# A change to a kernel

A Trainium2 kernel in Tile. Each change is traced through the code before it is run; then its result is given, and at the end why.

## The inputs

From the reference program:

~~~python
D_MODEL = 2048
BATCH = 1
SEQ = 256
DEPTH = 2
A_WIDTH = D_MODEL // 2
A_HEADS = 8
A_HEAD_DIM = A_WIDTH // A_HEADS
GMLP_CHUNK = 128
B_WIDTH = D_MODEL // 2
B_HEAD_DIM = 128
B_HEADS = B_WIDTH // B_HEAD_DIM
HGRN_CHUNK = 64
C_HEAD_DIM = 128
C_HEADS = D_MODEL // C_HEAD_DIM
ATTN_BLOCK = 128
FFN_HIDDEN = ((8 * D_MODEL // 3 + 255) // 256) * 256
CONV_WIDTH = 3
RMS_EPS = 1e-6
N_AB = (DEPTH + 1) // 2
N_C = DEPTH // 2
AB_IN = 2 * A_WIDTH + 4 * B_WIDTH
C_IN = 4 * D_MODEL + C_HEADS
kernel_name = "hybrid_gmlp_hgrn2_fox_convffn"
_drawn_inputs = setup_inputs
def setup_inputs(seed: int = 0) -> dict:
    key = jax.random.key(seed)
    ks = jax.random.split(key, 20)
    f32 = jnp.float32
    def dense(k, shape, fan_in):
        return jax.random.normal(k, shape, f32) * (fan_in ** -0.5)
    def gain(k, shape):
        return 1.0 + 0.02 * jax.random.normal(k, shape, f32)
    def small(k, shape, s=0.02):
        return s * jax.random.normal(k, shape, f32)
    return {
        "x": jax.random.normal(ks[0], (BATCH, SEQ, D_MODEL), f32),
        "mix_norm": gain(ks[1], (DEPTH, D_MODEL)),
        "ab_w_in": dense(ks[2], (N_AB, D_MODEL, AB_IN), D_MODEL),
        "ab_sp_w": dense(ks[3], (N_AB, A_HEADS, GMLP_CHUNK, GMLP_CHUNK), GMLP_CHUNK),
        "ab_sp_b": small(ks[4], (N_AB, A_HEADS, GMLP_CHUNK)),
        "ab_v_norm": gain(ks[5], (N_AB, A_WIDTH)),
        "hgrn_gamma": small(ks[6], (DEPTH + 1, B_WIDTH)),
        "hgrn_o_norm": gain(ks[7], (N_AB, B_HEAD_DIM)),
        "ab_w_out": dense(ks[8], (N_AB, A_WIDTH + B_WIDTH, D_MODEL), A_WIDTH + B_WIDTH),
        "c_w_in": dense(ks[9], (N_C, D_MODEL, C_IN), D_MODEL),
        "c_b_f": small(ks[10], (N_C, C_HEADS), 0.1),
        "c_q_norm": gain(ks[11], (N_C, C_HEAD_DIM)),
        "c_k_norm": gain(ks[12], (N_C, C_HEAD_DIM)),
        "c_w_out": dense(ks[13], (N_C, D_MODEL, D_MODEL), D_MODEL),
        "ffn_norm": gain(ks[14], (DEPTH, D_MODEL)),
        "ffn_w_up": dense(ks[15], (DEPTH, D_MODEL, 2 * FFN_HIDDEN), D_MODEL),
        "ffn_conv_w": dense(ks[16], (DEPTH, CONV_WIDTH, 2 * FFN_HIDDEN), CONV_WIDTH),
        "ffn_conv_b": small(ks[17], (DEPTH, 2 * FFN_HIDDEN)),
        "ffn_w_down": dense(ks[18], (DEPTH, FFN_HIDDEN, D_MODEL), FFN_HIDDEN),
    }
def setup_inputs(seed=0):
    import zlib
    import numpy as np
    out = dict(_drawn_inputs(seed))
    spreads = {}
    factors = {'ab_sp_b': 5.729,
     'ab_v_norm': 7.688,
     'hgrn_gamma': 8.0,
     'hgrn_o_norm': 5.718,
     'c_b_f': 5.06,
     'c_q_norm': 8.0,
     'c_k_norm': 8.0,
     'ffn_norm': 2.862,
     'ffn_conv_b': 3.042}
    for name, (base, spread) in spreads.items():
        noise = np.random.default_rng([zlib.crc32(name.encode()), seed]).standard_normal(out[name].shape)
        drawn = base * np.exp(spread * noise) if base else spread * noise
        out[name] = __import__('jax').numpy.asarray(drawn.astype(out[name].dtype))
    for name, factor in factors.items():
        out[name] = (out[name] * factor).astype(out[name].dtype)
    return out
~~~

## The kernel

This version passes the check below. Parts that the changes do not touch are left out, as marked.

~~~python
import math
from contextlib import ExitStack
import concourse.bass as bass
import concourse.tile as tile
from concourse import mybir
from concourse._compat import with_exitstack
F32 = mybir.dt.float32
F32R = mybir.dt.float32r
U16 = mybir.dt.uint16
AF = mybir.ActivationFunctionType
ALU = mybir.AluOpType
AX = mybir.AxisListType
P = 128
S = 256
D = 2048
KT = D // P
NH = 8
CH = 16
HID = 5632
HT = HID // P
STEPS = ((3, 1), (3, 1), (3, 2), (2, 0))
BLK = 32
LAG = 6
FORGET = 4
PAIR = 5
WAIT = 4
PACE = 4
EPS = 1e-6
WARM = 8
FETCH = {0: (0, 1), 1: (1, 1), 2: (2, 2), 4: (4, 2), 6: (6, 2), 8: (8, 2), 10: (10, 2), 12: (12, 2), 14: (14, 2)}
LANE = 64
SMALL = 4
LEVELS = (64, 32, 16, 8, 4, 2, 1)
NL = len(LEVELS)
MCOLS = 2 * (NL + 1) * P
C_MIX, C_FFN, C_GAM = 0, 32, 64
C_ON, C_VN, C_QN, C_KN, C_BF = 88, 89, 97, 98, 99
C_CW = 100
C_CB = C_CW + 2 * 3 * 2 * HT
NPP = C_CB + 2 * 2 * HT
K_ID, K_TRI, K_CM, K_REV = 0, 128, 256, 384
NK = K_REV + P
LNEXP = "natural_log_exp_and_others"
TABLE = {AF.Ln: LNEXP, AF.Exp: LNEXP, AF.Sigmoid: "sigmoid_and_others",
         AF.Gelu: "gelu_and_others", AF.Silu: "silu_and_others"}
@with_exitstack
def tile_trunk(ctx: ExitStack, tc: tile.TileContext, x, pp_d, cst_d, mlev_d, msk_d,
               w_v, w_f, w_g, w_i, w_q, w_u, w_abo, w_cf, w_cqkv, w_cg, w_co, w_up, w_dn, spw_d, spb_d, out):
    nc = tc.nc
    V, SC, PE = nc.vector, nc.scalar, nc.tensor
    cp = ctx.enter_context(tc.tile_pool(name="cp", bufs=1))
    wp = ctx.enter_context(tc.tile_pool(name="wp", bufs=4))
    apool = ctx.enter_context(tc.tile_pool(name="ap", bufs=KT))
    tp = ctx.enter_context(tc.tile_pool(name="tp", bufs=2))
    pm = ctx.enter_context(tc.tile_pool(name="pm", bufs=4, space=bass.MemoryType.PSUM))
    count = [0]
    def nm(base):
        count[0] += 1
        return f"{base}_{count[0]}"
    xT = []
    xload = []
    for c0, n in ((0, 1), (1, 1), (2, 2), (4, 2), (6, 2), (8, 4), (12, 4)):
        t = cp.tile([P, n, S], F32, tag=f"x{c0}", name=f"x{c0}")
# ... lines 64 to 66 left out
    pp = cp.tile([P, -(-NPP // LANE) * LANE], F32, tag="pp", name="pp")
    cst = cp.tile([P, NK], F32, tag="cst", name="cst")
    ones = cp.tile([P, P], F32, tag="ones", name="ones")
    one1 = cp.tile([P, LANE], F32, tag="one1", name="one1")[:, 0:1]
# ... lines 71 to 76 left out
    def act(out_, in_, func, **kw):
        name = TABLE.get(func)
        if name is not None and name != epoch["set"]:
            ld = SC.preload_act_table_set(name)
            for o in epoch["ops"]:
                tc.add_manual_dep(ld.ins, o.ins.name, order, reason="table order")
            epoch.update(set=name, load=ld, ops=[ld])
        r = SC.activation(out_, in_, func, **kw)
        if name is not None:
            tc.add_manual_dep(r.ins, epoch["load"].ins.name, order, reason="table order")
            epoch["ops"].append(r)
        return r
    def view(ap, off, *dims):
        return bass.AP(ap.tensor, ap.offset + off, [list(ap.ap[0])] + [list(d) for d in dims])
    def back(ap):
        return view(ap, P - 1, (-1, P))
    def turned(ap):
        return view(ap, 0, (1, 2), (2, P))
    def bank():
        return psum["pool"].tile([P, 512], F32, tag="px", name=nm("px"), bufs=psum["banks"])
    def banks(stack, n):
        psum.update(pool=stack.enter_context(tc.tile_pool(name=nm("px"), bufs=1, space=bass.MemoryType.PSUM)), banks=n)
        return psum["pool"]
    psum = {}
    flight, queue = [], []
    steps = [0]
    def tick():
        steps[0] += 1
        while queue and len(flight) < depth[0]:
            flight.append(queue.pop(0))
        for g in list(flight):
            if next(g, flight) is flight:
                flight.remove(g)
    depth = [2]
    def start(g):
        if next(g, g) is not g:
            flight.append(g)
    warm = pm.tile([P, 512], F32, tag="pm", name="warm")
    for i in range(WARM):
        PE.matmul(warm[:, 0:P], ones, ones, start=True, stop=True)
    def drain():
        while flight or queue:
            tick()
    deep = {"pool": None, "turn": 0, "dma": None}
    def in_turn(r):
        if deep["dma"] is not None:
            tc.add_manual_dep(r.ins, deep["dma"].ins.name, order, reason="queue order")
        deep["dma"] = r
    def fetch_x(k):
        if k in FETCH:
            c0, n = FETCH[k]
            t, i, _ = part[c0]
            in_turn(nc.sync.dma_start(t[:, i:i + n], x[:, c0:c0 + n, :]))
    def three(n):
        deep["turn"] += 1
        wpool, pool, nw, ns = wp, wp, 4, 3
        if deep["pool"] is not None:
            if deep["more"] == 2 and deep["turn"] > 12 and deep["turn"] % 5 in (1, 3):
                wpool, pool, nw, ns = deep["pool"], deep["pool"], 2, 2
            elif deep["more"] == 1 and deep["turn"] % 4 == 3:
                pool, ns = deep["pool"], 1
        w = wpool.tile([P, n], F32, tag="w", name=nm("w"), bufs=nw)
        wh = pool.tile([P, n], F32R, tag="wh", name=nm("wh"), bufs=ns)
        wl = pool.tile([P, n], F32R, tag="wl", name=nm("wl"), bufs=ns)
        return w, wh, wl
    def halves(w, wh, wl):
        r = deep["wh"] = SC.activation(wh, w, AF.Copy)
        deep["wl"] = V.tensor_tensor(wl, w, wh.bitcast(F32), ALU.subtract)
        return r
    before = {}
    def in_order(what, r):
        if what in before:
            tc.add_manual_dep(r.ins, before[what].ins.name, order, reason="piece order")
        before[what] = r
    def weights(src, n, rows=None):
        w, wh, wl = three(n)
        in_order("w", nc.sync.dma_start(w if rows is None else w.rearrange("p (m c) -> p m c", m=rows), src))
        halves(w, wh, wl)
        for what in ("wh", "wl"):
            in_order(what, deep[what])
        return wh, wl
    def project_first(wsrc, norm, then):
        ps = [[pm.tile([P, 512], F32, tag="pm", name=nm("pm")) for _ in range(2)] for _ in range(2)]
        def piece(k, c, g, wh, wl, ks, T):
            for i in ks:
                a = norm.a[k + i]
                for j, (o, t) in enumerate(((0, wh), (0, wl), (S, wh))):
                    PE.matmul(ps[g][T], a[:, o + T * P:o + (T + 1) * P], t[:, i * 512:(i + 1) * 512],
                              start=k + i + j == 0, stop=k + i == KT - 1 and j == 2)
        for k in range(0, KT // 2, 2):
            w3 = [three(1024) for _ in range(2)]
            if k < SMALL:
# ... lines 169 to 182 left out
                for i in range(2):
                    for g in range(2):
                        for j, (o, t) in enumerate(((0, 1), (S, 1), (0, 2))):
                            for T in range(2):
                                PE.matmul(ps[g][T], norm.a[k + i][:, o + T * P:o + (T + 1) * P],
                                          w3[g][t][:, i * 512:(i + 1) * 512], start=k + i + j == 0, stop=False)
                continue
# ... lines 190 to 216 left out
    def project(wsrc, acts, chunks=(8, 8), k0=0, run=2, narrow=False, parts=None):
        ps = pm.tile([P, 512], F32, tag="pm", name=nm("pm"))
        nk = sum(chunks)
        done = 0
        for c in chunks:
# ... lines 222 to 225 left out
            for k1 in range(0, c, run):
                ks = range(k1, min(k1 + run, c))
                if narrow:
                    for k in ks:
                        for j, t in enumerate((wh, wh, wl)):
                            o = S if j == 1 else 0
                            PE.matmul(ps[:, 0:S], t[:, k * P:(k + 1) * P], acts[done + k][:, o:o + S],
                                      start=done + k + j == 0, stop=j == 2 and done + k == nk - 1)
                    continue
                for k in ks:
                    PE.matmul(ps, wh[:, k * P:(k + 1) * P], acts[done + k],
                              start=done + k == 0, stop=False, skip_group_check=True)
                for k in ks:
                    deep["last"] = PE.matmul(ps[:, S:2 * S], wl[:, k * P:(k + 1) * P], acts[done + k][:, 0:S],
                                             start=False, stop=done + k == nk - 1, skip_group_check=True)
            done += c
        return ps
    def project_tok(wsrc, norm, room=None):
        ps = [pm.tile([P, 512], F32, tag="pm", name=nm("pm")) for _ in range(2)]
        for k in range(0, KT, 2):
# ... lines 246 to 252 left out
            for T in range(2):
                for i in range(2):
# ... lines 255 to 258 left out
                    h, l = (t[:, i * 512:(i + 1) * 512] for t in (wh, wl))
                    PE.matmul(ps[T], ah, h, start=k + i == 0, stop=False)
                    PE.matmul(ps[T], ah, l, start=False, stop=False)
                    deep["last"] = PE.matmul(ps[T], al, h, start=False, stop=k + i == KT - 1)
        return ps
    def project_four(w4, acts, n, k0=0, ks=None, ps=None, more=False):
        begun = ps is not None
        ps = ps or [pm.tile([P, 512], F32, tag="pm", name=nm("pm")) for _ in range(2)]
        ks = ks or range(0, n, 2)
        for k in ks:
# ... lines 269 to 271 left out
            for T in range(2):
                for i in range(2):
                    a = acts(k + i) if callable(acts) else acts[k + i]
                    ah, al = a[:, T * P:(T + 1) * P], a[:, S + T * P:S + (T + 1) * P]
                    h, l = (view(t, i * P, (2 * P, 4), (1, P)) for t in (wh, wl))
                    PE.matmul(ps[T], ah, h, start=not begun and k + i == ks[0], stop=False)
                    PE.matmul(ps[T], ah, l, start=False, stop=False)
                    deep["mm"] = deep["last"] = PE.matmul(ps[T], al, h, start=False,
                                                          stop=not more and k + i == ks[-1] + 1)
        return ps
    def transposed(src, tmp, dst, queues=(nc.sync, nc.gpsimd)):
        blocks(src, tmp)
        moves(tmp, dst, queues)
    def blocks(src, tmp):
        for T in range(2):
            V.transpose(tmp.rearrange("p (b m i t) -> p b m i t", b=4, m=4, t=2)[:, :, :, :, T],
                        src(T).rearrange("p (m b j) -> p b m j", m=4, b=4))
    def moves(tmp, dst, queues=(nc.sync, nc.gpsimd), rows=range(4)):
        n = 2 * BLK
        for a in rows:
            for b in range(4):
                queues[(a + b) % len(queues)].dma_start(dst[BLK * b:BLK * (b + 1), :, a * n:(a + 1) * n],
                                  tmp[BLK * a:BLK * (a + 1), b * 4 * n:(b + 1) * 4 * n]
                                  .rearrange("p (m r) -> p m r", m=4))
    def split(dst, src, gain=None, eng=SC, turn=False):
# ... lines 297 to 314 left out
    def held(r, last="wh"):
        tc.add_manual_dep(r.ins, deep[last].ins.name, order, reason="not before")
    def split_pairs(dst, src, gain=None):
        src = view(src, 0, (2, 2), (1, 2), (4, P // 2))
        h, lo = (dst[:, i * S:(i + 1) * S].rearrange("p (t u n) -> p t u n", t=2, u=2) for i in range(2))
        r = SC.activation(h, src, AF.Copy, scale=1.0 if gain is None else gain)
        if gain is None:
            V.tensor_tensor(lo, src, h.bitcast(F32), ALU.subtract)
        else:
            for t in range(2):
                V.scalar_tensor_tensor(lo[:, t], src[:, t], gain, h[:, t].bitcast(F32), ALU.mult, ALU.subtract)
        return r
    def rsq(dst, src, n):
        tag = "sq" if dst.shape[-1] == S else "rm"
        cols = dst.shape[-1] if dst.shape[-1] == S else LANE // math.prod(dst.shape[1:-1])
        m, t = (tp.tile(list(dst.shape[:-1]) + [max(cols, dst.shape[-1])], F32, tag=tag, name=nm(n_))
                [..., 0:dst.shape[-1]] for n_ in ("rm", "rt"))
        V.tensor_scalar(m, src, 1.0 / n, EPS, ALU.mult, ALU.add)
        act(dst, m, AF.Ln)
        act(dst, dst, AF.Exp, scale=-0.5)
        V.scalar_tensor_tensor(t, dst, -0.5, dst, ALU.mult, ALU.mult)
        V.tensor_tensor(t, t, m, ALU.mult)
        V.scalar_tensor_tensor(dst, t, 1.5, dst, ALU.add, ALU.mult)
    def sumsq(dst, src, sq):
        V.tensor_tensor(sq, src, src, ALU.mult)
        V.tensor_reduce(dst, sq.rearrange("p (h d) -> p h d", d=P), AX.X, ALU.add)
    class Norm:
        def __init__(self, col, turn=False):
            self.col = col
            self.turn = turn
            self.Rt = None
            self.a = [None] * KT
            self.acc = cp.tile([P, S], F32, tag="acc", name=nm("acc"), bufs=2)
            self.n = 0
        def feed_split(self, k, eng=SC):
            a = apool.tile([P, 512], F32R, tag="a", name=nm("a"), bufs=KT)
            split(a, xT[k], pp[:, self.col + k:self.col + k + 1], eng, self.turn)
            self.a[k] = a
        def feed_square(self, k, eng=None):
            if self.n == 0:
                r = SC.activation(self.acc, xT[k], AF.Square)
            else:
                sq = tp.tile([P, S], F32, tag="sq", name=nm("sq"))
                r = SC.activation(sq, xT[k], AF.Square)
            if "mm" not in deep:
                tc.add_manual_dep(r.ins, deep["hold"].ins.name, order, reason="not before")
            if self.n:
                (eng or V).tensor_tensor(self.acc, self.acc, sq, ALU.add)
            self.n += 1
        def feed(self, k):
            self.feed_split(k)
            self.feed_square(k)
        def finish_tok(self):
            p2 = bank()
            for T in range(2):
                lhs = self.acc[:, T * P:(T + 1) * P] if not self.turn else view(self.acc, T, (2, P))
                r = PE.matmul(p2[:, 2 * T:2 * T + 2], lhs, ones[:, 0:2], start=True, stop=True)
                if "mm" in deep:
                    tc.add_manual_dep(r.ins, deep["mm"].ins.name, order, reason="not before")
            Rt = cp.tile([P, LANE], F32, tag="Rt", name=nm("Rt"), bufs=2)[:, 0:2]
            yield
            yield
            rsq(Rt, p2[:, 0:4].rearrange("p (t two) -> p t two", two=2)[:, :, 0], D)
            self.Rt = Rt
    def add_x(m, ps):
        t = tp.tile([P, S], F32, tag="ev", name=nm("ev"), bufs=3)
        SC.activation(t, ps[:, S:2 * S], AF.Copy)
        V.tensor_tensor(xT[m], xT[m], ps[:, 0:S], ALU.add)
        V.tensor_tensor(xT[m], xT[m], t, ALU.add)
    def add_four(q, ps, z, tmp, dst, nxt, halves=1, queues=(nc.sync, nc.gpsimd)):
        for T in range(2):
# ... lines 386 to 405 left out
    def mixer_ab(norm):
        es = ExitStack()
        hp = es.enter_context(tc.tile_pool(name="hp", bufs=1))
        px = banks(es, 2)
        def quad(n):
            return hp.tile([P, 512], F32R, tag="two", name=nm(n), bufs=2 * NH)
        def keep(n):
            return hp.tile([P, S], F32, tag="mg" if n == "mg" else "lf", name=nm(n), bufs=NH)
        gv = []
        def finish():
            for k in range(KT):
                norm.feed_square(k)
                if k % 2:
                    yield
            for _ in norm.finish_tok():
                pass
        for g, ps in enumerate(project_first(w_v, norm, lambda: queue.append(finish()))):
            v = hp.tile([P, 2, 512], F32, tag="tok", name=nm("gv"), bufs=2)
# ... lines 424 to 431 left out
        A = norm.a
        def fetch_late(*args):
            r = SC.dma_start(*args)
            tc.add_manual_dep(r.ins, deep["hold"].ins.name, order, reason="queue order")
        fetch_late(cst, cst_d)
        fetch_late(pp[:, C_FFN:C_CW], pp_d[:, C_FFN:C_CW])
        def wide(n):
            return hp.tile([P, 1024], F32, tag="QK", name=nm(n), bufs=2)
# ... lines 440 to 443 left out
        msk = hp.tile([P, NL * P], U16, tag="msk", name="msk")
        kst = hp.tile([P, NL - 1, 2, P], F32, tag="E", name="kst", bufs=2).rearrange("p a b c -> p (a b c)")[:, 0:NL * P]
        fetch_late(kst, msk_d)
        V.tensor_copy(msk, kst)
        near, tri = kst[:, (NL - 1) * P:NL * P], cst[:, K_TRI:K_TRI + P]
        two = hp.tile([P, 2, P], F32, tag="pairs", name="pairs")
        nc.gpsimd.tensor_tensor(two[:, 0], near, tri, ALU.mult)
        nc.gpsimd.tensor_tensor(two[:, 1], near, two[:, 0], ALU.subtract)
        nc.gpsimd.tensor_tensor(two, two, ident.unsqueeze(1).to_broadcast([P, 2, P]), ALU.add)
        V.tensor_tensor(wt[0], wt[0], cst[:, K_TRI:K_TRI + P].unsqueeze(1)
                        .to_broadcast([P, NH, P]), ALU.mult)
        mg = [keep("mg") for _ in range(NH)]
        def tied(r):
            tc.add_manual_dep(r.ins, deep["last"].ins.name, order, reason="not before")
            return r
        def mix(h, ps):
            for c in range(2):
                d0 = (h % 4) * P
                tied(PE.matmul(ps[:, c * P:(c + 1) * P], gv[h // 4][:, c, d0:d0 + P], wt[0][:, h],
                               start=True, stop=True))
            yield
            V.scalar_tensor_tensor(mg[h].rearrange("p (c t) -> p c t", c=2),
                                   ps[:, 0:S].rearrange("p (c t) -> p c t", c=2),
                                   pp[:, C_VN + h:C_VN + h + 1],
                                   wt[1][:, h].unsqueeze(1).to_broadcast([P, 2, P]),
                                   ALU.mult, ALU.add)
        ss = hp.tile([P, LANE], F32, tag="ss", name="ss")
        def mixes():
            for g in (1, 0):
                yield
                for T in range(2):
                    held(act(gv[g][:, T], last[T] if g else gv[0][:, T], AF.Gelu, scale=Rt[:, T:T + 1]))
            for g in (1, 0):
                for T in range(2):
                    i = (2 * g + T) * 4
                    j = hp.tile([P, 512], F32, tag="junk", name=nm("junk"), bufs=1)
                    held(V.tensor_tensor(j, gv[g][:, T], gv[g][:, T], ALU.mult), "wl")
                    V.tensor_reduce(ss[:, i:i + 4], j.rearrange("p (h d) -> p h d", d=P), AX.X, ALU.add)
                    yield
            yield
            rsq(ss[:, 0:2 * NH], ss[:, 0:2 * NH], P)
            bound()
            for g in range(2):
                yield
                for T in range(2):
                    i = (2 * g + T) * 4
                    v4 = gv[g][:, T].rearrange("p (h d) -> p h d", d=P)
                    held(V.tensor_tensor(v4, v4, ss[:, i:i + 4].unsqueeze(2).to_broadcast([P, 4, P]),
                                         ALU.mult), "wl")
            yield
            yield
            for h in range(0, NH, 2):
                ps = bank()
                both = [mix(h + i, ps[:, i * S:(i + 1) * S]) for i in range(2)]
                for m in both:
                    next(m)
                for m in both:
                    next(m, None)
                yield
        Rr = hp.tile([P, LANE], F32, tag="Rr", name="Rr")[:, 0:2]
        ra, rb = (hp.tile([P, LANE], F32, tag=n, name=n)[:, 0:BLK] for n in ("ra", "rb"))
        def mirror():
            yield
            held(V.tensor_copy(ra, Rt[:, 1:2].to_broadcast([P, BLK])), "wl")
            V.tensor_copy(Rr[:, 0:1], Rt[:, 0:1])
            V.transpose(rb, ra)
            V.transpose(ra, view(rb, BLK - 1, (-1, BLK)))
            for a in range(4):
                V.tensor_copy(Rr[BLK * (3 - a):BLK * (4 - a), 1:2], ra[BLK * a:BLK * (a + 1), 0:1])
        gam = pp[:, C_GAM:C_GAM + 3 * NH]
        gm = hp.tile([P, LANE], F32, tag="gm", name="gm")
        mx, sm_, lb, omlb = (gm[:, i * NH:(i + 1) * NH] for i in range(4))
        ge = gm[:, 4 * NH:7 * NH]
        g3 = [gam[:, i * NH:(i + 1) * NH] for i in range(3)]
        e3 = [ge[:, i * NH:(i + 1) * NH] for i in range(3)]
        def bound():
            V.tensor_tensor(mx, g3[0], g3[1], ALU.max)
            V.tensor_tensor(mx, mx, g3[2], ALU.max)
            for i in range(3):
                V.tensor_tensor(e3[i], g3[i], mx, ALU.subtract)
            act(ge, ge, AF.Exp)
            V.tensor_tensor(omlb, e3[1], e3[2], ALU.add)
            V.tensor_tensor(sm_, omlb, e3[0], ALU.add)
            V.reciprocal(sm_, sm_)
            V.tensor_tensor(omlb, omlb, sm_, ALU.mult)
            V.tensor_tensor(lb, e3[0], sm_, ALU.mult)
            V.tensor_scalar(lb, lb, 2.0 ** -63, None, ALU.max)
        queue.append(mirror())
        queue.append(mixes())
        lf, kq = [], []
        def gates(j, z):
            for _ in range(LAG):
                yield
            for i in range(4):
                l = keep("lf")
                t = hp.tile([P, 4, P], F32, tag="two", name=nm("kq"), bufs=2 * NH)
                first, second = view(z, i * S, (2, P)), view(z, (i + 1) * S - 1, (-2, P))
                held(act(l[:, 0:P], first, AF.Sigmoid))
                act(l[:, P:S], second, AF.Sigmoid)
                act(t[:, 0], first, AF.Sigmoid, scale=-1.0)
                act(t[:, 3], second, AF.Sigmoid, scale=-1.0)
                h = len(kq)
                ks = view(t, 0, (3 * P, 2), (1, P))
                V.tensor_scalar(ks, ks, omlb[:, h:h + 1], None, ALU.mult)
                lf.append(l)
                kq.append(t)
                yield
        for j in range(2):
            ps = project_four(w_f[4 * j:4 * j + 4], A, KT)
            z, tmp = (hp.tile([P, 1024], F32, tag="E", name=nm(n), bufs=2) for n in ("zf", "tmp"))
            for T in range(2):
                SC.activation(z[:, T * 512:(T + 1) * 512], ps[T], AF.Copy, scale=Rt[:, T:T + 1])
            t = hp.tile([P, 1024], F32, tag="o", name=nm("turn"), bufs=2)
            transposed(lambda T: z[:, T * 512:(T + 1) * 512], tmp, t.rearrange("p (m t) -> p m t", m=4))
            queue.append(gates(j, t))
        yB = [None] * KT
        depth[0] = 5
        itoks, left, os_ = [], [NH], []
        sos = hp.tile([P, LANE], F32, tag="so", name="sos")[:, 0:2 * NH].rearrange("p (j t h) -> p j t h", j=2, t=2)
        H = P // 2
        sts = [hp.tile([P, 2, P], F32, tag=f"st{i}", name=f"st{i}") for i in range(4)]
        for st in sts:
            V.memset(st[H:P, 0, 0:H], 0.0)
            V.memset(st[0:H, 1, H:P], 0.0)
        within = [px.tile([P, 512], F32, tag=f"lv{i}", name=f"lv{i}") for i in range(2)]
        for w in within:
            V.memset(w, 0.0)
        first = [0]
        def hgrn(h):
            l, t = lf[h], kq[h]
            d0 = (h % 4) * P
            while steps[0] < first[0]:
                yield
            first[0] = steps[0] + PACE
            yield
            yield
            SC.activation(l, l, AF.Identity, bias=lb[:, h:h + 1], scale=omlb[:, h:h + 1])
            st = sts[h % 4]
            kd = hp.tile([P, 2, P], F32, tag="kd", name=nm("kd"), bufs=1)
            inv = hp.tile([P, 2, H], F32, tag="inv", name=nm("inv"), bufs=1)
            later = view(l, 1, (P - 1, 2), (2, H))
            V.reciprocal(inv, later)
            SC.activation(view(kd, 0, (P + 1, 2), (2, H)), view(t, 0, (3 * P + 1, 2), (2, H)), AF.Copy)
            nc.gpsimd.tensor_tensor(view(kd, 1, (P - 1, 2), (2, H)), view(t, 1, (3 * P - 1, 2), (2, H)), inv, ALU.mult)
            qs = view(t, 2 * P + 1, (-P - 1, 2), (2, H))
            nc.gpsimd.tensor_tensor(qs, qs, later, ALU.mult)
            dg = within[1][:, P:2 * P]
            for T in range(2):
                for r in range(0, P, BLK):
                    c = T * H + r % H
                    tied(PE.matmul(dg[r:r + BLK, c:c + BLK], kd[:, T, r:r + BLK], t[:, 2 - T, r:r + BLK],
                                   start=True, stop=True))
            for r in (0, H):
                V.tensor_tensor(st[r:r + H, :, r:r + H], dg[r:r + H].rearrange("p (a b) -> p a b", a=2),
                                two[r:r + H, :, r:r + H], ALU.mult)
            yield
            qs = view(t, 2 * P, (1 - P, 2), (2, H))
            V.tensor_tensor(qs, qs, view(l, 0, (P + 1, 2), (2, H)), ALU.mult)
            E = hp.tile([P, NL - 1, 2, P], F32, tag="E", name=nm("E"), bufs=2)
            tot = l
            tots = hp.tile([P, S], F32, tag="tot", name=nm("tot"), bufs=1)
            for li in reversed(range(NL)):
                n = LEVELS[li]
                m = P // n
                for sl in range(2 if n > 1 else 0):
                    to = P + n if sl else 3 * P + n
                    SC.activation(E[:, li, sl].rearrange("p (b two n) -> p b two n", two=2, n=n),
                                  view(t, P * sl, (2 * n, 64 // n), (to, 2), (1, n)), AF.Copy)
                if li:
                    both = view(t, 0, (2 * P + n, 2), (2 * n, P // n), (1, n))
                    V.tensor_tensor(both, both, view(tot, 1, (-1, 2), (2, m), (0, n)), ALU.mult)
                    nt = tots[:, S - 2 * m:S - m]
                    V.tensor_tensor(nt, view(tot, 0, (2, m)), view(tot, 1, (2, m)), ALU.mult)
                    tot = nt
                else:
                    even = view(t, 0, (P, 2), (1, n))
                    V.tensor_tensor(even, even, view(tot, 1, (m, 2), (0, n)), ALU.mult)
                if n in (4, 16):
                    yield
            for _ in range(5):
                yield
            xps = bank()
            tied(PE.matmul(xps[:, 0:P], t[:, 0], t[:, 1], start=True, stop=True))
            for li in reversed(range(NL - 1)):
                d = within[(li - 1) // 4] if li else xps
                for r in range(0, P, BLK):
                    o, n = (H - r // H * H, H) if li == 0 else (r ^ BLK if li == 1 else r, BLK)
                    c = (li - 1) % 4 * P + o if li else P
                    deep["last"] = tied(PE.matmul(d[r:r + BLK, c:c + n], E[:, li, 0, r:r + BLK], E[:, li, 1, o:o + n],
                                                  start=True, stop=True))
            s128 = hp.tile([P, P], F32, tag="s128", name=nm("s128"), bufs=3)
            SC.activation(back(s128), xps[:, 0:P], AF.Copy)
            for r in (0, H):
                SC.activation(st[r:r + H, r // H, H - r:P - r], xps[r:r + H, P:P + H], AF.Copy)
            for li in reversed(range(1, NL - 1)):
                n = LEVELS[li]
                c = (li - 1) % 4 * P
                sv = view(st[:, 1], 0, (2 * n, 64 // n), (n - P, 2), (1, n))
                V.copy_predicated(sv, *(t_.rearrange("p (b two n) -> p b two n", two=2, n=n)
                                        for t_ in (msk[:, li * P:(li + 1) * P], within[(li - 1) // 4][:, c:c + P])))
            s1 = hp.tile([P, P], F32, tag="s1", name=nm("s1"), bufs=2)
            SC.activation(back(s1), st[:, 1], AF.Copy)
            for _ in range(5 + (h < NH - 1)):
                yield
            while len(itoks) <= h // 4 or steps[0] < itoks[h // 4][1] + 2:
                yield
            itok = itoks[h // 4][0]
            op = bank()
            i0, i1 = (itok[:, T, d0:d0 + P] for T in range(2))
            tied(PE.matmul(op[:, 0:P], st[:, 0], i0, start=True, stop=True))
            tied(PE.matmul(op[:, P:S], s128, i0, start=True, stop=False))
            tied(PE.matmul(op[:, P:S], s1, i1, start=False, stop=True))
            o = os_[h // 4]
            SC.activation(o[:, :, d0:d0 + P], op[:, 0:S].rearrange("p (t d) -> p t d", t=2), AF.Copy)
            so = sos[:, h // 4]
            ot = hp.tile([P, P], F32, tag="ot", name=nm("ot"), bufs=1)
            for T in range(2):
                SC.activation(ot, o[:, T, d0:d0 + P], AF.Square, scale=Rt[:, T:T + 1],
                              accum_out=so[:, T, h % 4:h % 4 + 1])
            if h % 4 == 3:
                yield
                rsq(so, so, P)
                V.tensor_tensor(so, so, Rt.unsqueeze(2).to_broadcast([P, 2, 4]), ALU.mult)
                for T in range(2):
                    o4 = o[:, T].rearrange("p (h d) -> p h d", d=P)
                    held(V.tensor_tensor(o4, o4, so[:, T].unsqueeze(2).to_broadcast([P, 4, P]), ALU.mult), "wl")
            left[0] -= 1
        gz = []
        def values(j):
            ps = project_tok(w_i[j], norm, lambda: hp.tile([P, 512], F32R, tag="ar", name=nm("ar"), bufs=2))
            itok = hp.tile([P, 2, 512], F32, tag="tok", name=nm("itok"), bufs=2)
            for T in range(2):
                SC.activation(itok[:, T], ps[T], AF.Copy, scale=Rr[:, T:T + 1])
            itoks.append((itok, steps[0]))
        silu = []
        def gated(j):
            while left[0] > NH - 4 * (j + 1):
                yield
            z, t = gz[j], os_[j].rearrange("p t c -> p (t c)")
            while len(silu) < j:
                yield
            yield
            for T in range(2):
                yield
                held(act(z[:, T], z[:, T], AF.Silu))
                V.tensor_tensor(z[:, T], z[:, T], os_[j][:, T], ALU.mult)
            yield
            tmp = hp.tile([P, 1024], F32, tag="tok", name=nm("tmp"), bufs=2)
            blocks(lambda T: z[:, T], tmp)
            yield
            silu.append(j)
            for _ in range(2 * (j == 0)):
                yield
            moves(tmp, t.rearrange("p (m t) -> p m t", m=4))
            for _ in range(LAG - 1):
                yield
            for i in range(4):
                y = yB[8 + 4 * j + i] = quad("yb")
                held(split_pairs(y, t[:, i * S:(i + 1) * S], pp[:, C_ON:C_ON + 1]))
                yield
        for h in range(NH):
            if h in (4, 7):
                values(len(itoks))
            while len(kq) <= h:
                tick()
            if h % 4 == 0:
                os_.append(hp.tile([P, 2, 512], F32, tag="o", name=nm("o"), bufs=2))
            ps = project(w_q[h], A)
            z = tp.tile([P, S], F32, tag="ev", name=nm("ev"), bufs=3)
            SC.activation(z, ps[:, S:2 * S], AF.Copy)
            V.tensor_tensor(kq[h][:, 2], ps[:, 0:P], z[:, 0:P], ALU.add)
            V.tensor_tensor(back(kq[h][:, 1]), ps[:, P:S], z[:, P:S], ALU.add)
            queue.append(hgrn(h))
        for j in range(2):
            ps = project_four(w_g[4 * j:4 * j + 4], A, KT)
            gz.append(wide("gz").rearrange("p (t c) -> p t c", t=2))
            for T in range(2):
                SC.activation(gz[j][:, T], ps[T], AF.Copy, scale=Rt[:, T:T + 1])
            queue.append(gated(j))
        def spatial(j, z):
            for _ in range(LAG):
                yield
            for i in range(4):
                b = 4 * j + i
                u = keep("zu")
                held(act(u.rearrange("p (t n) -> p t n", t=2), view(z, i * S, (1, 2), (2, P)), AF.Gelu))
                V.tensor_tensor(u, u, mg[b], ALU.mult)
                yB[b] = quad("ya")
                split(yB[b], u, turn=True)
                yield
        for j in range(2):
            ps = project_four(w_u[4 * j:4 * j + 4], A, KT)
            z, tmp = (hp.tile([P, 1024], F32, tag="E", name=nm(n), bufs=2) for n in ("zu", "tmp"))
            for T in range(2):
                SC.activation(z[:, T * 512:(T + 1) * 512], ps[T], AF.Copy, scale=Rt[:, T:T + 1])
            t = hp.tile([P, 1024], F32, tag="tok", name=nm("turn"), bufs=2)
            transposed(lambda T: z[:, T * 512:(T + 1) * 512], tmp, t.rearrange("p (m t) -> p m t", m=4))
            depth[0] = 4
            queue.append(spatial(j, t))
        nxt = Norm(C_FFN, turn=True)
        def product(k):
            n = (k + 8) % KT
            while yB[n] is None:
                tick()
            return yB[n]
        def stretch(q, ks, **kw):
            return project_four(w_abo[4 * q:4 * q + 4], product, KT, ks=ks, **kw)
        ahead = None
        for q in range(4):
# ... lines 753 to 760 left out
            z = hp.tile([P, 2, 512], F32, tag="tok", name=nm("zo"), bufs=2)
            tmp = hp.tile([P, 1024], F32, tag="E", name=nm("tmp"), bufs=2)
# ... lines 763 to 769 left out
    def mixer_c(norm):
        es = ExitStack()
        hp = es.enter_context(tc.tile_pool(name="cpool", bufs=1))
        dp = es.enter_context(tc.tile_pool(name="dp", bufs=1, space=bass.MemoryType.DRAM))
        deep.update(pool=es.enter_context(tc.tile_pool(name="cw", bufs=1)), turn=0, more=1)
        A = norm.a
        w2 = hp.tile([P, KT, CH], F32, tag="w2", name="w2")
        def fetch():
            for _ in range(FORGET):
                yield
            w = hp.tile([P, D], F32, tag="big", name="w_cf", bufs=1)
            nc.sync.dma_start(w, w_cf)
            for _ in range(LAG):
                yield
            held(V.tensor_tensor(w2, w.rearrange("p (k c) -> p k c", k=KT)[..., 0:CH],
                                 pp[:, norm.col:norm.col + KT].unsqueeze(2).to_broadcast([P, KT, CH]), ALU.mult), "wl")
# ... lines 786 to 792 left out
        gq = hp.tile([P, LANE], F32, tag="gq", name="gq")[:, 0:1]
        V.tensor_scalar(gq, pp[:, C_QN:C_QN + 1], pp[:, C_KN:C_KN + 1], float(P) ** -0.5, ALU.mult, ALU.mult)
        ct = hp.tile([P, 2, 2 * CH], F32, tag="ct", name="ct")[..., 0:CH]
        cb = hp.tile([P, D], F32, tag="big", name="cb", bufs=1).rearrange("p (h s) -> p h s", s=S)
        def forget():
            ps = pm.tile([P, 512], F32, tag="pm", name=nm("pm"))
            pr = bank()
            for g in range(4):
                PE.matmul(pr[BLK * g:BLK * (g + 1), 0:LANE], ones[:, 0:BLK], norm.acc[:, LANE * g:LANE * (g + 1)],
                          start=True, stop=True)
            for k in range(KT):
                r = k % 4 * BLK
                PE.matmul(ps[r:r + CH, 0:S], w2[:, k], xT[k], start=k < 4, stop=k >= KT - 4, skip_group_check=True)
            return ps, pr
        def sums(ps, pr):
            yield
            yield
            Rq = hp.tile([P, LANE], F32, tag="Rq", name="Rq")
            full = [hp.tile([P, 6, P], F32, tag="pt", name=nm("rows"), bufs=2).rearrange("p m q -> p (m q)")
# ... lines 812 to 816 left out
            R = rows[1][:, 2 * S:3 * S]
            c = rows[1][:, 0:2 * S].rearrange("p (g n) -> p g n", g=2)
            rsq(Rq, pr[:, 0:LANE], D)
            for g in range(4):
                SC.activation(R[:, LANE * g:LANE * (g + 1)], Rq[BLK * g:BLK * g + CH], AF.Copy)
            for g, t in ((1, c[:, 0]), (2, c[:, 1]), (3, f)):
                r = SC.activation(t, ps[BLK * g:BLK * g + CH, 0:S], AF.Copy)
                if g == 1:
                    held(r)
# ... lines 826 to 839 left out
            cd.insert(0, dp.tile([CH, S], F32, tag="cd", name="cd"))
            nc.gpsimd.dma_start(cd[0], fc[0:CH, :])
            spread(0)
        def spread(g):
            c = 4 * (g % 2)
            nc.gpsimd.dma_start(cb[:, c:c + 4], cd[0][4 * g:4 * g + 4].partition_broadcast(P))
        def columns(fc):
            ps = bank()
            for T in range(2):
                PE.transpose(ps[:, T * P:(T + 1) * P], fc[:, T * P:(T + 1) * P], ident)
            V.tensor_copy(ct, ps[:, 0:S].rearrange("p (t c) -> p t c", t=2)[..., 0:CH])
        left = [CH]
        os_, rss = [], []
        turn = [0]
        def attend(hs, q, k, v, o, rs, mark):
# ... lines 855 to 858 left out
            for h in hs:
                tq, tk = q[:, h % 4], k[:, h % 4]
                k0 = hp.tile([P, P], F32, tag="k0", name=nm("k0"), bufs=2)
                kk = hp.tile([P, 2, S], F32R, tag="kk", name=nm("kk"), bufs=2)
                qq = hp.tile([P, 2, P], F32R, tag="qq", name=nm("qq"), bufs=2)
# ... lines 864 to 872 left out
            sc = hp.tile([P, 6, P], F32, tag="sc", name=nm("sc"), bufs=1)
            scf = sc.rearrange("p a b -> p (a b)")
            sps = [bank() for _ in qks]
            for sp, (q0, k0, qq, kk) in zip(sps, qks):
                PE.matmul(sp[:, 0:P], q0, k0, start=True, stop=True)
            for sp, (q0, k0, qq, kk) in zip(sps, qks):
                for a, b in ((0, 0), (0, 1), (1, 0)):
                    PE.matmul(sp[:, P:3 * P], qq[:, a], kk[:, b], start=a + b == 0, stop=a == 1)
            sums = []
            for i, (h, sp) in enumerate(zip(hs, sps)):
# ... lines 883 to 890 left out
                mxs = hp.tile([P, LANE], F32, tag="mxs", name=nm("mxs"), bufs=2)[:, 0:2]
# ... lines 892 to 899 left out
            tmp = hp.tile([P, 6 * P], F32, tag="ptmp", name=nm("ptmp"), bufs=2)
# ... lines 901 to 905 left out
            yield
            n = 6 * BLK
            pt = hp.tile([P, 6, P], F32, tag="pt", name=nm("pt"), bufs=2)
            for a in range(4):
                for b in range(4):
                    nc.gpsimd.dma_start(pt[BLK * b:BLK * (b + 1), :, BLK * a:BLK * (a + 1)],
                                        tmp[BLK * a:BLK * (a + 1), b * n:(b + 1) * n]
                                        .rearrange("p (m r) -> p m r", m=6))
                if a == 1:
# ... lines 915 to 917 left out
            pair = [hp.tile([P, 2, S], F32R, tag=n, name=nm(n), bufs=1) for n in ("ph", "pl")]
# ... lines 919 to 922 left out
            vs, v1 = v
            ops = [bank() for _ in hs]
            for a, b in ((0, 0), (2, 2), (0, 1), (1, 0)):
                for i, h in enumerate(hs):
                    d0 = (h % 4) * P
                    if a == 2:
                        PE.matmul(ops[i][:, P:S], v1[:, d0:d0 + P], pt[:, 3 * i + 2], start=False, stop=False,
                                  skip_group_check=True)
                    else:
                        PE.matmul(ops[i][:, 0:S], vs[a][:, d0:d0 + P], pair[b][:, i], start=a + b == 0, stop=a == 1,
                                  skip_group_check=True)
            for op, h in zip(ops, hs):
                SC.activation(turned(o[:, h % 4]), op[:, 0:S].rearrange("p (t n) -> p t n", t=2), AF.Copy)
                left[0] -= 1
        def piece(tag, bufs):
            return hp.tile([P, 1024], F32, tag=tag, name=nm(tag), bufs=bufs).rearrange("p (t c) -> p t c", t=2)
        def flat(t):
            return t.rearrange("p t c -> p (t c)")
        def heads(t):
            return flat(t).rearrange("p (m t) -> p m t", m=4)
# ... lines 943 to 957 left out
        for g in range(CH // 4):
            qkv, mark = [], []
            ss = hp.tile([P, 2, 2, LANE // 4], F32, tag="ss", name=nm("ss"), bufs=2)[..., 0:4]
            for j in range(3):
# ... lines 962 to 967 left out
                if j == 2:
                    vs = [hp.tile([P, 512], F32R, tag=n, name=nm(n), bufs=2) for n in ("vh", "vl")]
                    v1 = hp.tile([P, 512], F32, tag="v", name=nm("v"), bufs=2)
# ... lines 971 to 981 left out
            rss.append(hp.tile([P, LANE], F32, tag="rs", name=nm("rs"), bufs=CH // 4)[:, 0:8]
                       .rearrange("p (t h) -> p t h", t=2))
            queue.extend(attend((h, h + 1), *qkv, os_[g], rss[g], mark) for h in range(4 * g, 4 * g + 4, 2))
        room, places = [], [("big", 4, 1)] + 2 * [("vh", 1, 2), ("vl", 1, 2)] + 4 * [("o", 2, CH // 4)]
        depth[0] = 3
        def gate(q, z):
# ... lines 988 to 1003 left out
            for i in range(4):
                if not room:
                    tag, n, of = places.pop(0)
                    w = hp.tile([P, n * 512], F32R, tag=tag, name=nm("yc"), bufs=of)
                    room.extend(w[:, c * 512:(c + 1) * 512] for c in range(n))
# ... lines 1009 to 1018 left out
        def product(k):
            while yB[k] is None:
                tick()
            return yB[k]
# ... lines 1023 to 1030 left out
    def ffn(l, norm, last):
        es = ExitStack()
        hp = es.enter_context(tc.tile_pool(name="fp", bufs=1))
        deep.update(pool=es.enter_context(tc.tile_pool(name="fw", bufs=1)), turn=0, more=2)
        A = norm.a
        depth[0] = 4
        nxt = None if last else Norm(C_MIX + KT)
        def room():
            return (hp.tile([P, 1024], F32, tag="tmp", name=nm("tmp"), bufs=1),
                    hp.tile([P, 4, S], F32, tag="zt", name=nm("zt"), bufs=2))
        def four(j0):
            ps = project_four(w_up[l, j0:j0 + 4], A, KT)
            tmp, zt = room()
            def empty():
                while norm.Rt is None:
                    yield
                z = [hp.tile([P, 512], F32, tag="z", name=nm("z"), bufs=2) for _ in range(2)]
                for T in range(2):
                    SC.activation(z[T], ps[T], AF.Copy, scale=norm.Rt[:, T:T + 1])
                transposed(lambda T: z[T], tmp, zt)
                for _ in range(LAG):
                    yield
            return zt, empty()
        def conv(z, j, half):
            def w(i):
                c = C_CW + (l * 3 + i) * 2 * HT + j
                return pp[:, c:c + 1]
            cb = C_CB + l * 2 * HT + j
            c = hp.tile([P, S], F32, tag="conv", name=nm("conv"), bufs=6)
            held(SC.activation(c, z, AF.Identity, bias=pp[:, cb:cb + 1], scale=w(2)))
            V.scalar_tensor_tensor(c[:, 1:], z[:, :S - 1], w(1), c[:, 1:], ALU.mult, ALU.add)
            V.scalar_tensor_tensor(c[:, 2:], z[:, :S - 2], w(0), c[:, 2:], ALU.mult, ALU.add)
            return c
        def up(j0):
            za, ea = four(j0)
            ca = []
            def gate():
                yield from ea
                for i in range(4):
                    a = conv(za[:, i], j0 + i, 0)
                    act(a, a, AF.Silu)
                    ca.append(a)
                    yield
            start(gate())
            zb, eb = four(HT + j0)
            def fill():
                yield from eb
                for i in range(4):
                    b = conv(zb[:, i], HT + j0 + i, 1)
                    V.tensor_tensor(b, b, ca[i], ALU.mult)
                    t = hp.tile([P, 512], F32R, tag="hid", name=nm("hid"), bufs=20)
                    split(t, b, turn=True)
                    hid.append(t)
                    yield
            start(fill())
        y = hp.tile([P, 2, D], F32, tag="y", name=nm("y"))
# ... lines 1087 to 1106 left out
        def finish_x(m):
            if last:
                t, i, end = part[m]
                if m >= KT - 4:
                    nc.sync.dma_start(out[:, m, :], xT[m])
                elif m == end:
                    nc.sync.dma_start(out[:, m - i:m + 1, :], t)
            else:
                nxt.feed(m)
        def down(k0, hid, first, final):
            n = len(hid)
            for q in range(4):
                if last and final and q == 3:
                    parts = None
                    for m in range(4 * q, KT):
# ... lines 1122 to 1127 left out
                        if not end:
                            t = tp.tile([P, S], F32, tag="ev", name=nm("ev"), bufs=3)
# ... lines 1130 to 1165 left out
def _constants(np):
# ... lines 1167 to 1174 left out
    mlev[:, 1, 0] = (r[:, None] <= r[None, :])[::-1, ::-1]
    msk = np.zeros((P, NL, P), np.float32)
    for i, n in enumerate(LEVELS):
        mid = (r // (2 * n)) * 2 * n + n - 1
# ... lines 1179 to 1182 left out
        block, half = r // (2 * n), r // n % 2
        msk[:, i] = (block[:, None] == block[None, :]) & (half[:, None] != half[None, :])
    return cst, mlev.reshape(P, MCOLS), msk.reshape(P, NL * P)
def kernel(**inputs):
    import numpy as np
# ... lines 1188 to 1191 left out
    def cols(v):
        return np.ascontiguousarray(v.reshape(-1, P).T)
    def blocks(w, n=P):
        k, m = w.shape
        return np.ascontiguousarray(
            w.reshape(k // P, P, m // n, n).transpose(2, 1, 0, 3)).reshape(m // n, P, k // P * n)
# ... lines 1198 to 1203 left out
    assert pp.shape == (P, NPP)
    cst, mlev, msk = _constants(np)
    def ab(part):
        c = "uvqfig".index(part) * (D // 2)
        return a["ab_w_in"][0][:, c:c + D // 2]
    wc = a["c_w_in"][0]
    wf = np.concatenate([wc[:, 4 * D:], np.zeros((D, P - CH), np.float32)], axis=1)
    arrays = {
        "x": a["x"][0].reshape(S, KT, P).transpose(2, 1, 0),
        "pp": pp, "cst": cst, "mlev": mlev, "msk": msk,
        "w_v": blocks(ab("v"), 512), "w_f": blocks(ab("f")), "w_g": blocks(ab("g")),
        "w_i": blocks(ab("i"), 512), "w_q": blocks(ab("q")), "w_u": blocks(ab("u")),
# ... lines 1216 to 1226 left out
    for name, v in arrays.items():
        v = np.ascontiguousarray(v)
        feed[f"in_{name}"] = v
        args.append(nc.dram_tensor(f"in_{name}", v.shape, F32, kind="ExternalInput").ap())
    args.append(nc.dram_tensor("out", (P, KT, S), F32, kind="ExternalOutput").ap())
# ... lines 1232 to 1236 left out
~~~

## The check

Each version is built for the chip and then run in the instruction-level simulator with its race detector on. The run must end, and the outputs must be finite and agree with the reference within bounds. A version can fail by a data race, a semaphore race, a deadlock, NaN or inf, wrong values, a read of memory that it has not written, or a refusal by the build. The simulator fills memory that was never written with NaN and refuses most reads of bytes that still belong to an earlier tile. Tile gives a tile its slot at its first write; tiles of one tag take their slots in the order in which the code first writes them, while other ready work may be reordered; a deadlock over slots is found when the kernel is built. The race detector takes semaphore waits and drains, with what follows from them, as order. Queue order serves between TensorE's matmuls and transposes, except in the row-tile case below; on another engine it does not order a compute instruction's write after an earlier compute instruction's read, whatever the distance. It also counts as data races, when nothing orders them, two engines on one PSUM bank and 32-partition quadrant, reads included; two matmuls from different row tiles of one tiling mode into one bank and quadrant; and two Pool instructions in which different Q7 cores both read or both write the same 16 partitions, the cores being counted from each operand's start partition. A wait on an engine's compute instruction covers its earlier compute instructions. Most reads of SBUF or PSUM bytes last written under another tensor's name are refused, padding included.

## Change 1, to the kernel above

~~~diff
--- before.py
+++ after.py
@@ -563,8 +563,7 @@
         H = P // 2
         sts = [hp.tile([P, 2, P], F32, tag=f"st{i}", name=f"st{i}") for i in range(4)]
         for st in sts:
-            V.memset(st[H:P, 0, 0:H], 0.0)
-            V.memset(st[0:H, 1, H:P], 0.0)
+            V.memset(st, 0.0)
         within = [px.tile([P, 512], F32, tag=f"lv{i}", name=f"lv{i}") for i in range(2)]
         for w in within:
             V.memset(w, 0.0)
@@ -587,15 +586,14 @@
             nc.gpsimd.tensor_tensor(view(kd, 1, (P - 1, 2), (2, H)), view(t, 1, (3 * P - 1, 2), (2, H)), inv, ALU.mult)
             qs = view(t, 2 * P + 1, (-P - 1, 2), (2, H))
             nc.gpsimd.tensor_tensor(qs, qs, later, ALU.mult)
-            dg = within[1][:, P:2 * P]
+            dg = bank()
             for T in range(2):
                 for r in range(0, P, BLK):
-                    c = T * H + r % H
-                    tied(PE.matmul(dg[r:r + BLK, c:c + BLK], kd[:, T, r:r + BLK], t[:, 2 - T, r:r + BLK],
+                    tied(PE.matmul(dg[r:r + BLK, T * BLK:(T + 1) * BLK], kd[:, T, r:r + BLK], t[:, 2 - T, r:r + BLK],
                                    start=True, stop=True))
-            for r in (0, H):
-                V.tensor_tensor(st[r:r + H, :, r:r + H], dg[r:r + H].rearrange("p (a b) -> p a b", a=2),
-                                two[r:r + H, :, r:r + H], ALU.mult)
+            for r in range(0, P, BLK):
+                V.tensor_tensor(st[r:r + BLK, :, r:r + BLK], dg[r:r + BLK, 0:2 * BLK].rearrange("p (a b) -> p a b", a=2),
+                                two[r:r + BLK, :, r:r + BLK], ALU.mult)
             yield
             qs = view(t, 2 * P, (1 - P, 2), (2, H))
             V.tensor_tensor(qs, qs, view(l, 0, (P + 1, 2), (2, H)), ALU.mult)
@@ -624,11 +622,12 @@
                 yield
             xps = bank()
             tied(PE.matmul(xps[:, 0:P], t[:, 0], t[:, 1], start=True, stop=True))
+            places = [(xps, P)] + [(within[0], i * P) for i in range(4)] + [(within[1], 0)]
             for li in reversed(range(NL - 1)):
-                d = within[(li - 1) // 4] if li else xps
                 for r in range(0, P, BLK):
                     o, n = (H - r // H * H, H) if li == 0 else (r ^ BLK if li == 1 else r, BLK)
-                    c = (li - 1) % 4 * P + o if li else P
+                    d, c = places[li]
+                    c += o if li else 0
                     deep["last"] = tied(PE.matmul(d[r:r + BLK, c:c + n], E[:, li, 0, r:r + BLK], E[:, li, 1, o:o + n],
                                                   start=True, stop=True))
             s128 = hp.tile([P, P], F32, tag="s128", name=nm("s128"), bufs=3)
@@ -637,10 +636,10 @@
                 SC.activation(st[r:r + H, r // H, H - r:P - r], xps[r:r + H, P:P + H], AF.Copy)
             for li in reversed(range(1, NL - 1)):
                 n = LEVELS[li]
-                c = (li - 1) % 4 * P
+                d, c = places[li]
                 sv = view(st[:, 1], 0, (2 * n, 64 // n), (n - P, 2), (1, n))
                 V.copy_predicated(sv, *(t_.rearrange("p (b two n) -> p b two n", two=2, n=n)
-                                        for t_ in (msk[:, li * P:(li + 1) * P], within[(li - 1) // 4][:, c:c + P])))
+                                        for t_ in (msk[:, li * P:(li + 1) * P], d[:, c:c + P])))
             s1 = hp.tile([P, P], F32, tag="s1", name=nm("s1"), bufs=2)
             SC.activation(back(s1), st[:, 1], AF.Copy)
             for _ in range(5 + (h < NH - 1)):
~~~

### Trace

1. The hunks, in order.
- Hunk 1: the two partial memsets of each `st` (tags `st0` to `st3`, [128, 2, 128] fp32) become one memset of the whole tile.
- Hunk 2: `dg` moves from `within[1][:, P:2 * P]` to a new `bank()` tile (tag `px`, bufs 2). The eight diagonal matmuls write columns `T*32:(T+1)*32`. Two 64-partition `tensor_tensor` become four 32-partition ones.
- Hunk 3: a table `places` replaces the computed target and column of the level matmuls (`xps`, `within[0]`, `within[1]`).
- Hunk 4: `copy_predicated` takes its source from `places[li]`.

2. Does `places` name the same addresses as before? The loop runs li = 5 down to 0, as NL = 7.
- Old: li=1..4 give `within[0]`, base (li-1)*128 = 0, 128, 256, 384. li=5 gives `within[1]`, base 0. li=0 gives `xps`, c = 128.
- New: `places[1..4]` = (`within[0]`, 0/128/256/384), `places[5]` = (`within[1]`, 0), `places[0]` = (`xps`, 128). `c += o if li else 0` adds o for li > 0 only.
- li=5, r=96: o=96, both write `within[1][96:128, 96:128]`. li=1, r=0: o=32, both write `within[0][0:32, 32:64]`. li=0, r=64: c=128, n=64 in both.
- Hunk 4: li=5 reads `within[1][:, 0:128]`, li=1 reads `within[0][:, 0:128]`, as before.
Hunks 3 and 4 rewrite the same accesses. `places` is local to `hgrn`.

3. Does the new read of `dg` touch unwritten PSUM? For r = 0, 32, 64, 96 and T = 0, 1 the matmuls write `dg[r:r+32, 0:32]` and `dg[r:r+32, 32:64]`. The reads are `dg[r:r+32, 0:64]`, exactly that area, written under the name of this tile. Each matmul has `start=True, stop=True`. The T=1 matmul clears the written-bits of the quadrant; the Trainium skill, PSUM — Partial Sum Buffer, states that this clears bits and leaves data, so the T=0 columns keep their values. Nothing accumulates.

4. Are the operands legal? Output [32, 32] at partition 0/32/64/96, lhsT `kd[:, T, r:r+32]` over all 128 partitions: column tiles of one row tile, which may share a bank. In the `tensor_tensor`, `dg` is the single PSUM input, `two` the single SBUF input, and all three operands start at partition r with shape [32, 2, 32]. `dg` is read by VectorE only and written by TensorE only, and Tile orders the two within one tensor.

5. Which parts of `st` did the old product write that the new one leaves alone? The old one wrote `st[r:r+64, :, r:r+64]`. Its source held 32×32 diagonal blocks and, off them, the zeros of `V.memset(w, 0.0)`: the level matmuls use only columns 0:128 of `within[1]`. So the old code rewrote zeros, on every head, into the off-diagonal 32-blocks (rows 0:32 × cols 32:64, rows 32:64 × cols 0:32, and likewise at 64) of both halves. The new code writes only diagonal 32-blocks. There the values agree: old `dg[r:r+32, T*64 + r%64 ...]` times `two[r:r+32, T, r:r+32]` is the same product. For heads 0 to 3 the off-diagonal blocks hold the zeros of the whole memset, so those heads match the old code exactly.

6. Heads 4 to 7 reuse `st = sts[h % 4]`. Do the off-diagonal blocks still hold head h-4's data where head h does not overwrite it?
- The other writers are the ScalarE copies `st[0:64, 0, 64:128]` and `st[64:128, 1, 0:64]`, rewritten in full each head and outside these blocks, and `copy_predicated` into `sv`.
- `sv` starts at `st[:, 1]` with steps (2n, 64/n), (n-128, 2), (1, n). Half 0 of block b lands in `st[:, 1]`, columns 2nb to 2nb+n. Half 1 lands at offset 128 + 2nb + n - 128, that is `st[:, 0]`, columns 2nb+n to 2nb+2n.
- The printed mask line is `(block == block) & (half != half)`. For li=1, n=32: `st[:, 1]` columns 0:32 are written on rows 32:64, and columns 64:96 on rows 96:128. `st[:, 0]` columns 32:64 are written on rows 0:32, and columns 96:128 on rows 64:96.
- The mask is the same for every head, so these four blocks are rewritten in full each time, before `back(s1)` and the `op` matmul read them.
- The complementary blocks (`st[:, 0]` rows 32:64 × cols 0:32, `st[:, 1]` rows 0:32 × cols 32:64, and those at 64) are not addressed by `sv` at li=1, which reaches only `st[:, 1]` columns 0:32 and 64:96 and `st[:, 0]` columns 32:64 and 96:128. For li=2..5, 2n ≤ 32, so the mask lies inside the diagonal 32-blocks, which the new product rewrites first.
- No instruction writes the complementary blocks after the memset, so they stay zero.
No stale value survives. Lines 1179 to 1182 of `_constants` are left out; the printed assignment to `msk[:, i]` is the one used here.

7. Does the extra `bank()` per head deadlock the two `px` slots? `banks(es, 2)` gives bufs 2, so a tile that finds both slots held needs the release of an earlier one. The segments between yields:
- `dg`: allocated, written and read with no `yield` in between.
- `xps`: allocated, written, read by `s128` and the two `st` copies before the next `yield`.
- `op`: allocated, written, read by the copy into `o` at once.
- `mixes`: `ps` is written by both `next(m)` and read by both `next(m, None)` before its `yield`.
- `finish_tok`: run to its end inside `finish` by `for _ in norm.finish_tok(): pass`.
Every `px` tile has all its readers traced before the next one is written. A new tile therefore waits only on instructions earlier in code order, which is itself a valid schedule. The `tied` edges point to `deep["last"]`, also traced earlier. First head: `dg`(0), later `xps`(0) and `op`(0), with `dg`(1) and others between, each complete. Last head: `dg`(7), `xps`(7), `op`(7), the same. No cycle forms.

8. PSUM space. `pm` has 4 banks, `px` 2, `lv0` and `lv1` 2: 8 of 8. `dg` joins the tag `px` at the same shape [128, 512], so the total is unchanged. SBUF gains no tile.

9. Slot reuse and removed orderings. A `dg` in a slot last held by `xps` or `op` follows ScalarE reads of that bank; the release of a tile depends on all its accessors, so the TensorE write waits for them. An `xps` after a `dg` waits for the four VectorE reads in the same way. The old code also tied the `dg` matmuls to readers of `within[1]`; those edges protected that bank only, which `dg` no longer touches. `within[1]` keeps its own tracked writes and reads. `kd` (bufs 1) is still released through the matmuls that read it.

10. Neighbours on VectorE. The whole memset of `st` now precedes the ScalarE copies into `st[0:64, 0, 64:128]` as a write after write on the same tile, which Tile tracks. The four new products start in four quadrants, but none has two SBUF inputs, so the hang rule of the Trainium skill, VectorE: DVE Perf Modes, which needs two SBUF inputs in different quadrants, does not apply to them. The product of head h+4 follows the TensorE read `st[:, 0]` and the ScalarE read `st[:, 1]` of head h through tracked edges on the same tile.

11. Weighing. Hunks 3 and 4 change no address, the new `dg` is fully written before it is read, and the ring of two banks has no tile open across a yield. The riskiest point is the reuse of `sts[h % 4]` without the zeros the old product restored. It is closed by `V.memset(st, 0.0)` and by the fixed mask `(block == block) & (half != half)`, which rewrites four off-diagonal blocks on every head and never touches the other four. The forecast is a pass; the remaining risk is a slot deadlock on `px`.

Verdict before the run: it passes the check (chance of passing: 88 in 100).

### Result

The version passed the check. It also gave the right result on a Trainium2 chip.

## Why change 1 passed

A near version read memory that it had not written, or went out of bounds:

~~~text
RuntimeError: Attempt to read data for psum tensor px_245_1416 (id: 23) accessed memory that's potentially conflicting with
  - px_156_878 (line 96, id: 13)
~~~

From that version to this one:

~~~diff
--- before.py
+++ after.py
@@ -564,6 +564,5 @@
         sts = [hp.tile([P, 2, P], F32, tag=f"st{i}", name=f"st{i}") for i in range(4)]
         for st in sts:
-            V.memset(st[H:P, 0, 0:H], 0.0)
-            V.memset(st[0:H, 1, H:P], 0.0)
+            V.memset(st, 0.0)
         within = [px.tile([P, 512], F32, tag=f"lv{i}", name=f"lv{i}") for i in range(2)]
         for w in within:
@@ -588,13 +587,12 @@
             qs = view(t, 2 * P + 1, (-P - 1, 2), (2, H))
             nc.gpsimd.tensor_tensor(qs, qs, later, ALU.mult)
-            dg = within[1][:, 0:P]
+            dg = bank()
             for T in range(2):
                 for r in range(0, P, BLK):
-                    c = T * H + r % H
-                    tied(PE.matmul(dg[r:r + BLK, c:c + BLK], kd[:, T, r:r + BLK], t[:, 2 - T, r:r + BLK],
+                    tied(PE.matmul(dg[r:r + BLK, T * BLK:(T + 1) * BLK], kd[:, T, r:r + BLK], t[:, 2 - T, r:r + BLK],
                                    start=True, stop=True))
-            for r in (0, H):
-                V.tensor_tensor(st[r:r + H, :, r:r + H], dg[r:r + H].rearrange("p (a b) -> p a b", a=2),
-                                two[r:r + H, :, r:r + H], ALU.mult)
+            for r in range(0, P, BLK):
+                V.tensor_tensor(st[r:r + BLK, :, r:r + BLK], dg[r:r + BLK, 0:2 * BLK].rearrange("p (a b) -> p a b", a=2),
+                                two[r:r + BLK, :, r:r + BLK], ALU.mult)
             yield
             qs = view(t, 2 * P, (1 - P, 2), (2, H))
@@ -625,5 +623,5 @@
             xps = bank()
             tied(PE.matmul(xps[:, 0:P], t[:, 0], t[:, 1], start=True, stop=True))
-            places = [(xps, P)] + [(within[0], i * P) for i in range(4)] + [(xps, 2 * P)]
+            places = [(xps, P)] + [(within[0], i * P) for i in range(4)] + [(within[1], 0)]
             for li in reversed(range(NL - 1)):
                 for r in range(0, P, BLK):
~~~

The change could most easily have broken at a read of a `bank()` tile that is wider than what the matmuls wrote. The check's rule decides it: most reads of bytes that still belong to an earlier tile are refused. `bank()` tiles rotate through two `px` slots and get no memset.

The near version put level li=5 at `(xps, 2 * P)`. Its four matmuls write only the 32×32 blocks `xps[r:r+32, 256+r:288+r]`, while `copy_predicated` reads all of `d[:, c:c + P]`, 128 partitions by columns 256:384. Twelve of sixteen blocks still belonged to an earlier `px` tile. That fits the message: `px_245_1416` conflicting with `px_156_878`, both `bank()` tiles. The message names no instruction, so the pair is likely `xps` and an earlier holder of its slot. The mask selects none of those blocks, so the values would likely be right on a chip (not run).

Here `(within[1], 0)` keeps that source in `lv1`, which `V.memset(w, 0.0)` wrote whole under its own name; the passing kernel relied on the same memset. The new `dg = bank()` has no memset, and `dg[r:r + BLK, 0:2 * BLK]` reads exactly the 64 columns that the matmuls wrote. `V.memset(st, 0.0)` supplies the zeros that the narrower product no longer writes.

The trace in hindsight. Steps 2, 3 and 6 decided it: `places` names the old addresses, the read of `dg` equals its written area, and the untouched blocks of `st` stay zero. Step 2 closed the li=5 read by "as before" and did not name `V.memset(w, 0.0)` as its cover, which is where the near version failed; step 5 cites that memset only for the old `dg`. Step 6 rested on the printed `msk[:, i]` line beside left-out lines of `_constants`. The result settles the doubt about a `px` slot deadlock, and the right values in the simulator and on the chip agree with step 6.

To carry over. When a matmul target moves between a memset PSUM tile and a rotating `bank()` tile, compare the partitions and columns written with the full access pattern of every reader, `copy_predicated` included. A mask of zero does not narrow what the simulator counts as read.
